# A change to a kernel

A Trainium2 kernel in raw Bass. Each change is traced through the code before it is run; then its result is given, and at the end why.

## The inputs

From the reference program:

~~~python
D_MODEL = 1024
BATCH = 1
SEQ = 512
DEPTH = 1
DEC_BATCH = 1
DEC_SEQ = 512
PAST_LEN = 128
MIX_WIDTH = D_MODEL
MLA_WIDTH = MIX_WIDTH // 2
POOL_WIDTH = MIX_WIDTH - MLA_WIDTH
N_HEADS = 8
QK_NOPE_DIM = 64
QK_ROPE_DIM = 32
QK_HEAD_DIM = QK_NOPE_DIM + QK_ROPE_DIM
V_HEAD_DIM = MLA_WIDTH // N_HEADS
Q_LORA_RANK = D_MODEL // 4
KV_LORA_RANK = D_MODEL // 8
ROPE_THETA = 10000.0
Q_BLOCK = 128
POOL_WINDOWS = (2, 4, 8, 16)
N_POOL_GROUPS = len(POOL_WINDOWS)
POOL_GROUP_DIM = POOL_WIDTH // N_POOL_GROUPS
IN_WIDTH = Q_LORA_RANK + KV_LORA_RANK + QK_ROPE_DIM + POOL_WIDTH
D_FF = 2816
CONV_WIDTH = 3
PLE_DIM = 256
EPS = 1e-6
kernel_name = 'hybrid_mla_pool_encoder'
_drawn_inputs = setup_inputs
def setup_inputs(seed: int = 0) -> dict:
    key = jax.random.key(seed)
    ks = jax.random.split(key, 24)
    f32 = jnp.float32
    def nrm(k, shape, fan_in):
        return jax.random.normal(k, shape, f32) * (fan_in ** -0.5)
    def gain(k, shape):
        return 1.0 + 0.05 * jax.random.normal(k, shape, f32)
    L = DEPTH
    return {
        'x_prompt': jax.random.normal(ks[0], (BATCH, SEQ, D_MODEL), f32),
        'x_sample': jax.random.normal(ks[1], (DEC_BATCH, DEC_SEQ, D_MODEL), f32),
        'p_prompt': jax.random.normal(ks[2], (DEPTH, BATCH, SEQ, PLE_DIM), f32),
        'p_sample': jax.random.normal(ks[3], (DEPTH, DEC_BATCH, DEC_SEQ, PLE_DIM), f32),
        'norm1': gain(ks[4], (L, D_MODEL)),
        'w_in': nrm(ks[5], (L, D_MODEL, IN_WIDTH), D_MODEL),
        'q_a_norm': gain(ks[6], (L, Q_LORA_RANK)),
        'w_q_b': nrm(ks[7], (L, Q_LORA_RANK, N_HEADS, QK_HEAD_DIM), Q_LORA_RANK),
        'kv_a_norm': gain(ks[8], (L, KV_LORA_RANK)),
        'w_kv_b': nrm(ks[9], (L, KV_LORA_RANK, N_HEADS, QK_NOPE_DIM + V_HEAD_DIM), KV_LORA_RANK),
        'pool_w': nrm(ks[10], (L, N_POOL_GROUPS, POOL_GROUP_DIM, POOL_GROUP_DIM), POOL_GROUP_DIM),
        'pool_scale': gain(ks[11], (L, POOL_WIDTH)),
        'w_out': nrm(ks[12], (L, MIX_WIDTH, D_MODEL), MIX_WIDTH),
        'norm2': gain(ks[13], (L, D_MODEL)),
        'w_up': nrm(ks[14], (L, D_MODEL, 2 * D_FF), D_MODEL),
        'conv_w': nrm(ks[15], (L, CONV_WIDTH, 2 * D_FF), CONV_WIDTH),
        'conv_b': 0.02 * jax.random.normal(ks[16], (L, 2 * D_FF), f32),
        'w_down': nrm(ks[17], (L, D_FF, D_MODEL), D_FF),
        'norm3': gain(ks[18], (L, D_MODEL)),
        'w_ple_gate': nrm(ks[19], (L, D_MODEL, D_MODEL), D_MODEL),
        'b_ple_gate': 0.02 * jax.random.normal(ks[20], (L, D_MODEL), f32),
        'w_ple_proj': nrm(ks[21], (L, PLE_DIM, D_MODEL), PLE_DIM),
        'final_norm': gain(ks[22], (D_MODEL,)),
    }
def setup_inputs(seed=0):
    import zlib
    import numpy as np
    out = dict(_drawn_inputs(seed))
    spreads = {}
    factors = {'q_a_norm': 8.0,
     'kv_a_norm': 8.0,
     'conv_b': 18.047,
     'norm3': 200.0,
     'b_ple_gate': 200.0,
     'pool_scale': 8.0,
     'norm2': 6.879,
     'p_prompt': 2.794,
     'p_sample': 2.796,
     'w_ple_gate': 3.976,
     'w_ple_proj': 2.785}
    for name, (base, spread) in spreads.items():
        noise = np.random.default_rng([zlib.crc32(name.encode()), seed]).standard_normal(out[name].shape)
        drawn = base * np.exp(spread * noise) if base else spread * noise
        out[name] = __import__('jax').numpy.asarray(drawn.astype(out[name].dtype))
    for name, factor in factors.items():
        out[name] = (out[name] * factor).astype(out[name].dtype)
    return out
~~~

## The kernel

This version passes the check below. Parts that the changes do not touch are left out, as marked.

~~~python
from contextlib import ExitStack
import numpy as np
import concourse.bass as bass
from concourse import mybir
F32 = mybir.dt.float32
F32R = mybir.dt.float32r
ACT = mybir.ActivationFunctionType
ALU = mybir.AluOpType
AX_X = mybir.AxisListType.X
P = 128
D = 1024
S = 512
NSEQ = 2
KT = D // P
TT = S // P
Q_RANK, KV_RANK, ROPE, NOPE, V_DIM, HEADS = 256, 128, 32, 64, 64, 8
HEAD = NOPE + ROPE
# ... lines 18 to 24 left out
LINE = 16
# ... lines 26 to 29 left out
T_IN, T_POOL, T_ATT, T_OUT = 0, 8, 9, 17
# ... lines 31 to 34 left out
def encoder(nc, x, p_in, w, y, consts):
    with ExitStack() as ctx:
# ... lines 37 to 41 left out
        XT = sb("XT", [P, NSEQ * KT * S])
        XH = sb("XH", [P, NSEQ, KT, S], F32R)
        XL = sb("XL", [P, NSEQ, KT, S], F32R)
        xt = XT[:, :].rearrange("p (s k t) -> p s k t", s=NSEQ, k=KT)
        R = sb("R", [P, NSEQ, S])
        ident = sb("ident", [P, P])
        ones = sb("ones", [P, P])
        WR = sb("WR", [P, 2, KT, P])
        WH = sb("WH", [P, 2, KT, P], F32R)
        WL = sb("WL", [P, 2, KT, P], F32R)
        diag = sb("diag", [P, TT, P])
        edge = sb("edge", [P, 4, 2 * PAD])
        V_COL, R_COL, SSX, NB, RS, RC, FS, FV, FR, HALF, CP = 0, 40, 80, 88, 92, 96, 100, 116, 124, 132, 140
        col = sb("col", [P, LINE * -(-(CP + 32) // LINE)])
        SF = sb("SF", [P, LINE * -(-5124 // LINE)])
# ... lines 57 to 59 left out
        WDHL = sb("WDHL", [P, 2, 2, D], F32R)
        CHL = sb("CHL", [P, 2, 3, NSEQ, S], F32R)
        xtok = [v.rearrange("p (a d) -> p a d", a=TT) for v in (SF[:, 0:TT * D], TL[:, :])]
        prow = XT[:, 8192 - 512:8192 - 128].rearrange("p (a d) -> p a d", a=3)
        SQ = SF[:, 0:1024].rearrange("p (s t) -> p s t", s=NSEQ)
        SQT = SF[:, 1028:1540]
        ub = SF[:, 1540:1540 + 2 * UB].rearrange("p (s t) -> p s t", s=NSEQ)
        w1, w2 = SF[:, 2596:2596 + UB], SF[:, 3124:3124 + UB]
        win = [(w1, w2), (TL[:, D:D + UB], TL[:, 3 * D:3 * D + UB])]
# ... lines 69 to 82 stand in the diff
        GR = SF[:, 4100:5124].rearrange("p (a t) -> p a t", a=2)
        GH, GL = GHL[:, 0, :, 0, :], GHL[:, 1, :, 0, :]
        sq3 = [SF[:, 2052:2564], SF[:, 2564:3076]]
        ptok = TL[:, 0:2048].rearrange("p (s t d) -> p s t d", s=NSEQ, t=TT)
        PLR = SF[:, 3076:3588].rearrange("p (a k m) -> p a k m", a=2, k=2)
        GZ = SF[:, 3588:4612].rearrange("p (a t) -> p a t", a=2)
        GS = [SF[:, 4612:5124], SF[:, 1540:2052]]
        PLH = WDHL[:, 0].rearrange("p k (a m) -> p a k m", m=P)
        PLL = WDHL[:, 1].rearrange("p k (a m) -> p a k m", m=P)
        PH, PL = CHL[:, 0], CHL[:, 1]
        gain_row = TL[:, 0:D]
        OT = TL[:, D:4 * D].rearrange("p (a d) -> p a d", a=3)
        ps = [ctx.enter_context(nc.psum_tensor(f"ps{b}", [P, 512], F32)) for b in range(8)]
# ... lines 96 to 115 left out
        acc_ready, acc_free = sem("acc_ready"), sem("acc_free")
        kr_step, kr_ready, kr_hi, kr_done = sem("kr_step"), sem("kr_ready"), sem("kr_hi"), sem("kr_done")
# ... lines 118 to 121 left out
        q_proj, k_proj, v_proj, v_copied = sem("q_proj"), sem("k_proj"), sem("v_proj"), sem("v_copied")
        q_step, q_rot, qf_ready, q_hi, q_lo = sem("q_step"), sem("q_rot"), sem("qf_ready"), sem("q_hi"), sem("q_lo")
        k_hi, k_lo = sem("k_hi"), sem("k_lo")
        s_ready, max_ready, exp_done, rc_ready, p_norm = (sem(n) for n in (
            "s_ready", "max_ready", "exp_done", "rc_ready", "p_norm"))
        p_tr, pt_ready, o_ready, o_hi, o_lo = (sem(n) for n in ("p_tr", "pt_ready", "o_ready", "o_hi", "o_lo"))
# ... lines 128 to 140 left out
        def slot(n):
            return n % 2
        def f_bank(g):
            return ps[[2, 3, 6, 7, 2, 3, 6, 7, 2, 3, 6, 7, 0, 1, 4, 5][g]]
        def mm3(pe, out, wh, wl, xh, xl, first, last):
            pe.matmul(out, wh, xh, start=first, stop=False)
            pe.matmul(out, wh, xl, start=False, stop=False)
            return pe.matmul(out, wl, xh, start=False, stop=last)
        def split_w_hi(act, n, free, count, cols=KT, base=0):
            if free is not None:
                act.wait_ge(free, count)
            act.activation(WH[:, slot(n), base:cols, :], WR[:, slot(n), base:cols, :], ACT.Copy).then_inc(w_hi, 1)
        def split_w_lo(dve, n, count, cols=KT, base=0):
            dve.wait_ge(w_hi, count + 1)
            dve.tensor_tensor(WL[:, slot(n), base:cols, :], WR[:, slot(n), base:cols, :],
                              WH[:, slot(n), base:cols, :].bitcast(F32), ALU.subtract).then_inc(w_lo, 1)
        def windows(eng, g, s, steps):
# ... lines 158 to 161 left out
            eng.wait_ge(acc_free, 2 * (7 - g) + s + 1)
# ... lines 163 to 183 left out
            eng.tensor_tensor(PD[:, s, g, S - PAD:S], e1, u[:, S:S + PAD], ALU.subtract).then_inc(diff_ready[s], 1)
# ... lines 185 to 189 left out
        def _(sp):
            sp.dma_start(ident[:, :], consts["ident"]).then_inc(ident_in, 16)
# ... lines 192 to 199 left out
            def load_in(n):
                sp.wait_ge(w_lo, n - 1)
                sp.dma_start(WR[:, slot(n), :, :], wtile(w["w_in"][:, cols_in[n]:cols_in[n] + P])).then_inc(win_in[slot(n)], 16)
# ... lines 203 to 209 left out
            for h in (1, 0):
                sp.dma_start(xt_dram[:, h * 4096:(h + 1) * 4096], XT[:, h * 4096:(h + 1) * 4096]).then_inc(xt_spilled[h], 16)
# ... lines 212 to 214 left out
            sp.dma_start(WR[:, slot(T_POOL), 4:8, :], w["pool_w"].rearrange("g c d -> c g d")).then_inc(poolw_in, 16)
            with sp.Fori(0, HEADS // 2) as i:
                sp.wait_ge(w_lo, i * 2 + (T_ATT - 1))
                for k in range(2):
                    sp.dma_start(WR[:, slot(T_ATT), 2 * k:2 * k + 2, 0:HEAD],
                                 w["w_q_b"][k * P:(k + 1) * P, bass.ds(i * 2, 2), :]).then_inc(wq_in, 16)
                sp.wait_ge(w_lo, i * 2 + T_ATT)
                sp.dma_start(WR[:, slot(T_ATT + 1), 0:2, :], w["w_kv_b"][:, bass.ds(i * 2, 2), :]).then_inc(wkv_in, 16)
            for s in range(NSEQ):
                if s == 0:
# ... lines 225 to 231 stand in the diff
                    for c in range(2):
                        n = T_OUT + s * KT + c
                        sp.wait_ge(w_lo, i * 2 + (n - 1))
                        sp.dma_start(WR[:, slot(n), :, :], wtile(w["w_out"][:, bass.ds(i * P * 2 + c * P, P)])).then_inc(ring_in[slot(n)], 16)
            sp.dma_start(ptok[:, 0], p_in[0].rearrange("(t p) d -> p t d", p=P)).then_inc(p_in_sem, 16)
            sp.dma_start(ptok[:, 1], p_in[1].rearrange("(t p) d -> p t d", p=P)).then_inc(p_in_sem, 16)
            def load_up(i, c):
# ... lines 239 to 241 left out
                sp.dma_start(WR[:, slot(n), :, :], wtile(w["w_up"][:, bass.ds(i * 2 * P + f, P)])).then_inc(ring_in[slot(n)], 16)
            def store_g(i, f):
                sp.wait_ge(g_ready, i * 4 + (2 * f + 2))
                sp.dma_start(g_dram[:, bass.ds(i * 4 * S + f * 2 * S, 2 * S)],
# ... lines 246 to 255 left out
            def load_down(s, k, c):
                j = s * FT + c
                sp.wait_ge(w_lo, k + (T_DN + j - 1))
                sp.dma_start(WR[:, slot(T_DN + j), :, :],
                             w["w_down"][bass.ds(k * P + c * P, P), :].rearrange("p (a m) -> p a m", m=P)).then_inc(ring_in[slot(T_DN + j)], 16)
            def load_g(s, k, c, first=False):
# ... lines 262 to 264 left out
                sp.dma_start(GR[:, slot(j), :], g_dram[:, bass.ds(k * 2 * S + (c * 2 * S + s * S), S)]).then_inc(g_in[slot(j)], 16)
# ... lines 266 to 293 left out
            def gate_load(k):
                m, n = k % KT, T_GATE + k
                sp.wait_ge(w_lo, n - 1)
                sp.dma_start(WR[:, slot(n), :, :], wtile(w["w_ple_gate"][:, m * P:(m + 1) * P])).then_inc(ring_in[slot(n)], 16)
# ... lines 298 to 314 left out
        def _(pe):
# ... lines 316 to 339 left out
            def spread(q, bank):
                pe.wait_ge(diag_ready, q + 1)
                pe.matmul(ps[bank][:, :], ones[:, :], diag[:, :, :], start=True, stop=True).then_inc(rb_ready, 1)
            pe.wait_ge(ident_in, 16)
            pe.wait_ge(gains_in, 16 * 7)
            pe.transpose(ps[7][:, 0:NPAR - N1], prow[0:NPAR - N1, 2, :], ident[0:NPAR - N1, 0:NPAR - N1]).then_inc(par_tr, 1)
# ... lines 346 to 350 left out
            pe.transpose(ps[7][:, 88:176], prow[0:88, 1, :], ident[0:88, 0:88]).then_inc(par_tr, 1)
# ... lines 352 to 356 left out
            for n in range(1, 8):
                pe.wait_ge(w_lo, n + 1)
                for s in range(NSEQ):
                    if n >= 2:
                        pe.wait_ge(acc_free, 2 * (n - 2) + s + 1)
# ... lines 362 to 377 left out
                        ins = sums(6, s)
                    ins.then_inc(ss_ready, 1)
                if n == 5:
# ... lines 381 to 387 stand in the diff
                    pe.wait_ge(qf_ready, i * 4 + j)
                    pe.wait_ge(k_lo, i * 4 + j)
                for k in range(2):
                    ins = mm3(pe, ps[0][:, :], WH[:, slot(T_ATT), 2 * k + h, :], WL[:, slot(T_ATT), 2 * k + h, :],
                              CHL[:, 0, k, s, :], CHL[:, 1, k, s, :], k == 0, k == 1)
                ins.then_inc(q_proj, 1)
# ... lines 394 to 442 stand in the diff
                pe.wait_ge(d_lo, q + 1)
                if q >= 2:
                    pe.wait_ge(mix_lo, q - 1)
                ins = mm3(pe, ps[6 + q % 2][:, :], WH[:, slot(T_POOL), 4 + g, :], WL[:, slot(T_POOL), 4 + g, :],
                          XH[:, s, 4 + g, :], XL[:, s, 4 + g, :], True, True)
                ins.then_inc(mix_ready, 1)
            def pair(i, last):
                for u in range(4 * TT):
                    if u % TT == 2:
                        if u // TT < 2:
                            project(i, u // TT + 2)
                        elif not last:
                            project(i + 1, u // TT - 2)
                    turn(i, u)
                    if u + 3 < 4 * TT:
# ... lines 458 to 469 stand in the diff
            pe.wait_ge(v_ready, 3)
            project(0, 0, first=True)
            mix(0)
            mix(1)
# ... lines 474 to 480 stand in the diff
            scores(0, 0, first=True)
            scores(0, 1, first=True)
            scores(0, 2)
# ... lines 484 to 492 stand in the diff
                if not fresh:
# ... lines 494 to 507 stand in the diff
            def up(i, c, fresh=False, seqs=range(NSEQ)):
                n = T_UP + c
                pe.wait_ge(w_lo, i * 4 + (n + 1))
                for s in seqs:
                    if c >= 2:
                        pe.wait_ge(u_ready, i * 8 + 2 * (c - 2) + s + 1)
                    elif not fresh:
                        pe.wait_ge(u_ready, i * 8 + (2 * c + s - 3))
                    for k in range(KT):
                        if fresh and c == 0:
                            pe.wait_ge(x2_lo, s * KT + k + 1)
                        ins = mm3(pe, ps[2 * (c % 2) + s][:, :], WH[:, slot(n), k, :], WL[:, slot(n), k, :],
                                  XH[:, s, k, :], XL[:, s, k, :], k == 0, k == KT - 1)
                    ins.then_inc(up_ready, 1)
            def turn_p(s):
                pe.wait_ge(p_in_sem, 16 * (s + 1))
                for k in range(2):
                    for t in range(TT):
                        ins = pe.transpose(ps[4 + 2 * s + k][:, t * P:(t + 1) * P], ptok[:, s, t, k * P:(k + 1) * P], ident[:, :])
                    ins.then_inc(p_tr_ready, 1)
            def down(s, q, c, first=False, last=False):
# ... lines 529 to 531 left out
                for m in range(KT):
                    if first and s:
# ... lines 534 to 627 left out
        def _(act):
# ... lines 629 to 638 left out
            def x_unit(u):
                s, f = divmod(u, KT)
                act.wait_ge(x_tr, u + 1)
                act.activation(XH[:, s, f, :], ps[4 + u % 3][:, :], ACT.Copy, scale=par[:, N1 + f:N1 + f + 1]).then_inc(x_hi, 1)
            def squares(s):
                for t in range(TT):
# ... lines 645 to 647 left out
                    act.activation(SF[:, 4096:5120], xtok[s][:, t, :], ACT.Square,
                                   accum_out=col[:, SSX + s * TT + t:SSX + s * TT + t + 1]).then_inc(x_sq, 1)
# ... lines 650 to 662 left out
            def copy_r(q, bank):
                act.wait_ge(rb_ready, q + 1)
                act.activation(R[:, q % 2, :], ps[bank][:, :], ACT.Copy).then_inc(r_copied, 1)
            copy_r(B_X, 4)
            copy_r(B_X + 1, 5)
            def c_split(c, s):
                act.activation(CHL[:, 0, c, s, :], cs[:, c, s, :], ACT.Copy).then_inc(c_hi, 1)
            for n in range(8):
                if n + 2 < 8:
                    act.wait_ge(win_in[slot(n)], 16 * ((n + 2) // 2 + 1))
                    split_w_hi(act, n + 2, acc_ready, 2 * (n + 1))
                elif n + 2 == T_POOL:
                    act.wait_ge(poolw_in, 16)
                    split_w_hi(act, T_POOL, acc_ready, 2 * (n + 1), base=4)
                if n == 0:
# ... lines 678 to 684 stand in the diff
                        c_split(2, s)
                if n == 6:
                    for c in range(2):
                        for s in range(NSEQ):
                            act.wait_ge(c_applied, 2 + 2 * c + s + 1)
                            c_split(c, s)
            act.wait_ge(rot_done, 4)
            split_w_hi(act, T_ATT, acc_ready, 16, cols=4)
# ... lines 693 to 727 stand in the diff
                        exponent(i, u + 2)
                    elif not last:
                        exponent(i + 1, u + 2 - 4 * TT)
                    turned(i, u)
                    if u % TT == 2:
                        if u // TT < 2:
                            k_split(i, u // TT + 2)
                        elif not last:
                            k_split(i + 1, u // TT - 2)
                    if u % TT == 3:
                        if u // TT < 2:
# ... lines 739 to 746 stand in the diff
                        else:
                            act.wait_ge(rot_done, i * 2 + 6)
                        split_w_hi(act, T_ATT, q_proj, i * 4 + 4, cols=KT if last else 4)
                    if u == 8:
                        if last:
                            act.wait_ge(ring_in[slot(T_OUT + 1)], 16)
# ... lines 753 to 762 stand in the diff
                act.activation(XH[:, s, 4 + g, :], PD[:, s, g, :], ACT.Copy).then_inc(d_hi, 1)
            def mix_split(q):
                g, s = 3 - q // 2, q % 2
                act.wait_ge(mix_ready, q + 1)
                act.activation(XH[:, s, 4 + g, :], ps[6 + q % 2][:, :], ACT.Copy,
# ... lines 768 to 774 left out
            mix_split(0)
            mix_split(1)
            k_split(0, 1)
# ... lines 778 to 795 stand in the diff
            def x_hi_of(s, m, g, done):
                act.activation(XH[:, s, bass.ds(m, 1), :], xt[:, s, bass.ds(m, 1), :], ACT.Copy,
                               scale=par[:, bass.ds(g + m, 1)]).then_inc(done, 1)
            for s in range(NSEQ):
                with act.Fori(0, KT // 4) as i:
# ... lines 801 to 806 left out
            with act.Fori(0, KT) as m:
# ... lines 808 to 811 left out
            def convolve(i, c):
                f, val = divmod(c, 2)
                for s in range(NSEQ):
# ... lines 815 to 818 left out
                    elif f or not isinstance(i, int) or i:
# ... lines 820 to 840 left out
            for s in range(NSEQ):
                for k in range(2):
                    act.wait_ge(p_tr_ready, 2 * s + k + 1)
                    act.activation(PH[:, k, s, :], ps[4 + 2 * s + k][:, :], ACT.Copy).then_inc(p_hi, 1)
            def g_split(q, j):
                act.wait_ge(g_in[slot(j)], q * 8 + 16 * (j // 2 + 1))
                act.activation(GH[:, slot(j), :], GR[:, slot(j), :], ACT.Copy).then_inc(g_hi, 1)
# ... lines 848 to 879 left out
            def ple_hi(k, free, count):
                act.wait_ge(ple_in[k % 2], 16 * (k // 2 + 1))
                act.wait_ge(free, count)
                act.activation(PLH[:, k % 2], PLR[:, k % 2], ACT.Copy).then_inc(pl_hi, 1)
# ... lines 884 to 893 left out
            def finish(tiles):
                for t in tiles:
                    for h in range(2):
# ... lines 897 to 900 left out
                        act.activation(SQ[:, h, :], f_bank(g)[:, :], ACT.Square,
                                       accum_out=col[:, FS + g:FS + g + 1]).then_inc(f_sq, 1)
# ... lines 903 to 919 left out
        def _(dve):
            def f32(v):
                return v.bitcast(F32)
            dve.memset(ones[:, :], 1.0).then_inc(consts_set, 1)
            dve.memset(col[:, HALF:HALF + 8], -0.5).then_inc(consts_set, 1)
# ... lines 925 to 927 left out
            def x_unit(u):
# ... lines 929 to 931 left out
                dve.scalar_tensor_tensor(XL[:, s, f, :], ps[4 + u % 3][:, :], par[:, N1 + f:N1 + f + 1],
                                         f32(XH[:, s, f, :]), ALU.mult, ALU.subtract).then_inc(x_split, 1)
# ... lines 934 to 944 left out
            def diagonal(q, cols):
                dve.wait_ge(col_ready, cols)
# ... lines 947 to 960 left out
            def times_r(n, s, out):
                dve.wait_ge(r_copied, s + 1)
                dve.wait_ge(acc_ready, 2 * n + s + 1)
                return dve.tensor_tensor(out, ps[2 * (n % 2) + s][:, :], R[:, s, :], ALU.mult).then_inc(acc_free, 1)
            chained = 0
            for n in range(8):
                if n == 0:
                    split_w_lo(dve, 2, 2)
                    for s in range(NSEQ):
                        kr = (w1, w2)[s][:, 0:S]
                        times_r(n, s, kr)
                        dve.wait_ge(acc_free, s + 1)
                        if s:
                            dve.wait_ge(kr_ready, s)
                        dve.tensor_tensor(SQT[NOPE:HEAD, :], kr[HEAD:P, :], tab_k[HEAD:P, :], ALU.mult).then_inc(kr_step, 1)
                        dve.tensor_tensor(SQ[NOPE:HEAD, s, :], kr[NOPE:HEAD, :], tab_k[NOPE:HEAD, :], ALU.mult).then_inc(kr_step, 1)
                        dve.wait_ge(kr_step, 2 * s + 2)
                        dve.tensor_tensor(SQ[NOPE:HEAD, s, :], SQ[NOPE:HEAD, s, :], SQT[NOPE:HEAD, :], ALU.add).then_inc(kr_ready, 1)
# ... lines 979 to 985 stand in the diff
                    if n == 1:
                        dve.wait_ge(xt_spilled[1], 16)
                    for s in range(NSEQ):
                        times_r(n, s, cs[:, c, s, :])
                        dve.wait_ge(acc_free, 2 * n + s + 1)
                else:
# ... lines 992 to 995 left out
                    if n == 7:
                        split_w_lo(dve, T_ATT, T_ATT, cols=4)
                        split_w_lo(dve, T_ATT + 1, T_ATT + 1, cols=2)
# ... lines 999 to 1005 left out
                if n == 2:
                    dve.wait_ge(ss_ready, 1)
                    mean(col[:, V_COL + 8:V_COL + 16], ps[6][:, 0:8], KV_RANK, v_ready)
# ... lines 1009 to 1011 left out
                if n == 4:
# ... lines 1013 to 1016 left out
                    for s in range(NSEQ):
                        dve.wait_ge(c_hi, s + 1)
                        dve.tensor_tensor(CHL[:, 1, 2, s, :], cs[:, 2, s, :], f32(CHL[:, 0, 2, s, :]), ALU.subtract).then_inc(c_lo, 1)
                    dve.wait_ge(ss_ready, 2)
                    mean(col[:, V_COL + 16:V_COL + 24], ps[6][:, 0:8], Q_RANK, v_ready)
                if n == 5:
                    diagonal(B_Q + 1, 3)
                if n == 6:
# ... lines 1025 to 1029 left out
                    for c in range(2):
                        for s in range(NSEQ):
                            dve.wait_ge(c_hi, 2 + 2 * c + s + 1)
                            dve.tensor_tensor(CHL[:, 1, c, s, :], cs[:, c, s, :], f32(CHL[:, 0, c, s, :]),
                                              ALU.subtract).then_inc(c_lo, 1)
                if n in (4, 5):
                    chained = windows(dve, 7 - n, 0, chained)
                if n == 4:
# ... lines 1038 to 1044 stand in the diff
                dve.wait_ge(q_step, i * 4 + j + 1)
                dve.wait_ge(qf_ready, i * 4 + j + 1)
# ... lines 1047 to 1057 stand in the diff
                dve.tensor_reduce(col[:, NB + u % 4:NB + u % 4 + 1], ps[2 + u % 2][:, :], AX_X, ALU.max,
                                  negate=True).then_inc(max_ready, 1)
            def normalise(i, u):
# ... lines 1061 to 1074 stand in the diff
                    if u + 2 < 4 * TT:
                        maximum(i, u + 2)
                    elif not last:
                        maximum(i + 1, u + 2 - 4 * TT)
                    if u % TT == 0:
                        if u // TT < 3:
                            lows(i, u // TT + 1)
                        elif not last:
                            lows(i + 1, 0)
                    if u % TT == 2:
                        if u // TT < 2:
# ... lines 1086 to 1099 stand in the diff
                dve.scalar_tensor_tensor(XL[:, s, 4 + g, :], ps[6 + q % 2][:, :], par[:, PSC + g:PSC + g + 1],
                                         f32(XH[:, s, 4 + g, :]), ALU.mult, ALU.subtract).then_inc(mix_lo, 1)
            rotate(0, 0)
            lows(0, 0)
            mix_low(0)
            mix_low(1)
            rotate(0, 1)
            windows(dve, 0, 0, chained)
            for q in range(2, 6):
                mix_low(q)
            maximum(0, 0)
# ... lines 1111 to 1119 stand in the diff
                                         f32(XH[:, s, bass.ds(m, 1), :]), ALU.mult, ALU.subtract).then_inc(done, 1)
            for s in range(NSEQ):
                for h in range(2):
                    dve.wait_ge(xt_back[2 * s + h], 16)
                with dve.Fori(0, KT // 4) as i:
                    for c in range(4):
                        k = s * KT + c
                        dve.wait_ge(wo_ready, i * 4 + (k + 1))
                        dve.tensor_tensor(xt[:, s, bass.ds(i * 4 + c, 1), :], xt[:, s, bass.ds(i * 4 + c, 1), :], ps[c][:, :],
# ... lines 1129 to 1132 left out
            with dve.Fori(0, KT) as m:
                x_lo_of(1, m, N2, x2_hi, m + (KT + 1), x2_lo)
            dve.wait_ge(ss_ready, 3)
            mean(col[:, V_COL + 24:V_COL + 32], ps[6][:, 0:8], D, v_ready)
# ... lines 1137 to 1142 left out
            def scaled(i, c, s):
# ... lines 1144 to 1147 left out
                dve.tensor_tensor(U[:, s, 1:S + 1], ps[2 * (c % 2) + s][:, :], R[:, s, :], ALU.mult).then_inc(u_ready, 1)
# ... lines 1149 to 1178 left out
            for s in range(NSEQ):
                for k in range(2):
                    dve.wait_ge(p_hi, 2 * s + k + 1)
                    dve.tensor_tensor(PL[:, k, s, :], ps[4 + 2 * s + k][:, :], f32(PH[:, k, s, :]), ALU.subtract).then_inc(p_lo, 1)
            def g_low(q, j):
                dve.wait_ge(g_hi, q + (j + 1))
                dve.tensor_tensor(GL[:, slot(j), :], GR[:, slot(j), :], f32(GH[:, slot(j), :]), ALU.subtract).then_inc(g_lo, 1)
# ... lines 1186 to 1198 left out
            def x3_low(k):
                s, m = divmod(k, KT)
                dve.wait_ge(x3_hi, k + 1)
                dve.scalar_tensor_tensor(XL[:, s, m, :], xt[:, s, m, :], par[:, N3 + m:N3 + m + 1], f32(XH[:, s, m, :]),
                                         ALU.mult, ALU.subtract).then_inc(x3_lo, 1)
# ... lines 1204 to 1222 left out
            def ple_low(k):
                dve.wait_ge(pl_hi, k + 1)
                dve.tensor_tensor(PLL[:, k % 2], PLR[:, k % 2], f32(PLH[:, k % 2]), ALU.subtract).then_inc(pl_lo, 1)
            def gate(k):
# ... lines 1227 to 1231 left out
                dve.tensor_tensor(GZ[:, c, :], ps[c][:, :], R[:, s, :], ALU.mult).then_inc(gz_ready, 1)
# ... lines 1233 to 1241 left out
            def finish(tiles):
                def stats(t):
                    dve.wait_ge(f_sq, 2 * t + 2)
                    dve.tensor_tensor(col[:, FV + t:FV + t + 1], col[:, FS + 2 * t:FS + 2 * t + 1],
                                      col[:, FS + 2 * t + 1:FS + 2 * t + 2], ALU.add).then_inc(f_sum, 1)
# ... lines 1247 to 1249 left out
                for t in tiles:
# ... lines 1251 to 1255 left out
                    for h in range(2):
                        cols = slice(h * S, (h + 1) * S)
                        dve.scalar_tensor_tensor(OT[:, t % 3, cols], f_bank(2 * t + h)[:, :],
                                                 col[:, FR + t:FR + t + 1], gain_row[:, cols], ALU.mult, ALU.mult).then_inc(f_out, 1)
# ... lines 1260 to 1283 left out
        def _(pool):
            def rot_columns(n, k):
# ... lines 1286 to 1288 left out
                pool.tensor_copy(WR[:, slot(n), 0:k, HEAD + q:P], WR[:, slot(n), 0:k, NOPE:NOPE + q]).then_inc(rot_done, 1)
            def root(q, n, count):
                pool.wait_ge(v_ready, count)
                pool.tensor_tensor(col[:, R_COL + 4 * q:R_COL + 4 * q + n], col[:, V_COL + 4 * q:V_COL + 4 * q + n],
                                   col[:, HALF:HALF + n], ALU.pow).then_inc(col_ready, 1)
# ... lines 1294 to 1298 left out
            for s in range(NSEQ):
                pool.wait_ge(acc_free, 2 + s + 1)
                pool.tensor_tensor(SQ[:, s, :], cs[:, 2, s, :], cs[:, 2, s, :], ALU.mult).then_inc(sq_ready, 1)
            root(B_KV, 8, 2)
            for s in range(NSEQ):
                pool.wait_ge(acc_free, 6 + s + 1)
                pool.tensor_tensor(SQ[:, s, :], cs[:, 0, s, :], cs[:, 0, s, :], ALU.mult).then_inc(sq_part, 1)
# ... lines 1306 to 1309 left out
                pool.tensor_tensor(SQ[:, s, :], SQ[:, s, :], SQT, ALU.add).then_inc(sq_ready, 1)
# ... lines 1311 to 1318 left out
            rot_columns(T_ATT, 4)
            def diff_low(q):
                g, s = 3 - q // 2, q % 2
                pool.wait_ge(d_hi, q + 1)
                pool.tensor_tensor(XL[:, s, 4 + g, :], PD[:, s, g, :], XH[:, s, 4 + g, :].bitcast(F32), ALU.subtract).then_inc(d_lo, 1)
# ... lines 1324 to 1328 left out
            for i in range(1, HEADS // 2):
                pool.wait_ge(wq_in, i * 32 + 32)
                rot_columns(T_ATT, 4)
            def squares(s, m, ready, count, done):
                pool.wait_ge(ready, count)
                pool.tensor_tensor(SQT, xt[:, s, bass.ds(m, 1), :], xt[:, s, bass.ds(m, 1), :], ALU.mult).then_inc(sq_mul, 1)
# ... lines 1335 to 1340 stand in the diff
                with pool.Fori(0, KT) as m:
                    squares(s, m, x2_ready, m + (s * KT + 1), m + (s * KT + 1))
            root(B_X2, 8, 4)
            def place_taps(i, first=False):
                if not first:
                    pool.wait_ge(conv_done, i * 8)
                pool.tensor_copy(col[:, CP:CP + 16].rearrange("p (k f) -> p k f", f=2),
                                 par[:, 0:N1].rearrange("p (k f) -> p k f", f=FT)[:, :, bass.ds(i * 2, 2)]).then_inc(cp_ready, 1)
            place_taps(0, first=True)
            with pool.Fori(1, NPAIR) as i:
                place_taps(i)
            pool.wait_ge(g_ready, 4 * NPAIR)
            pool.memset(SQ[:, :, :], 0.0).then_inc(sq_zero, 1)
            pool.wait_ge(sq_zero, 2)
            for k in range(NSEQ * KT):
                s = k // KT
                pool.wait_ge(x3_sq, k + 1)
                pool.tensor_tensor(SQ[:, s, :], SQ[:, s, :], sq3[k % 2], ALU.add).then_inc(sq_sum, 1)
# ... lines 1359 to 1361 left out
            for t in range(NSEQ * TT):
                pool.wait_ge(f_v, t + 1)
                pool.tensor_tensor(col[:, FR + t:FR + t + 1], col[:, FV + t:FV + t + 1], col[:, HALF:HALF + 1],
# ... lines 1365 to 1396 left out
~~~

## The check

Each version is built for the chip and then run in the instruction-level simulator with its race detector on. The run must end, and the outputs must be finite and agree with the reference within bounds. A version can fail by a data race, a semaphore race, a deadlock, NaN or inf, wrong values, a read of memory that it has not written, or a refusal by the build. The simulator fills memory that was never written with NaN and refuses most reads of bytes that still belong to an earlier tile.

## Change 1, to the kernel above

~~~diff
--- before.py
+++ after.py
@@ -69,14 +69,14 @@
         tab_q, tab_k = SF[:, 4096:4608], SF[:, 4608:5120]
         PD = XT[:, 0:4096].rearrange("p (s g t) -> p s g t", s=NSEQ, g=4)
         cs = XT[:, 4096:7168].rearrange("p (c s t) -> p c s t", c=3, s=NSEQ)
-        PT = XT[:, 0:4096].rearrange("p (a k q) -> p a k q", a=2, k=TT)
-        PB = XT[:, 4096:6144].rearrange("p (a k) -> p a k", a=4)
-        VB = XT[:, 6144:7168].rearrange("p (k d) -> p k d", d=P)
-        QF = XT[:, 7168:8192].rearrange("p (a t) -> p a t", a=2)
+        PT = XT[:, :].rearrange("p (a k q) -> p a k q", a=4, k=TT)
+        PB = [SF[:, 0:512], SF[:, 512:1024], SF[:, 4608:5120], diag[:, :, :].rearrange("p t q -> p (t q)")]
+        VB = SF[:, 1540:3588].rearrange("p (a k d) -> p a k d", a=2, d=P)
+        QF = R
         QTMP = SQT
         QH, QL = GHL[:, 0], GHL[:, 1]
-        KH = WDHL[:, 0].rearrange("p h (s t) -> p h s t", s=NSEQ)
-        KL = WDHL[:, 1].rearrange("p h (s t) -> p h s t", s=NSEQ)
+        KH = WDHL[:, 0].rearrange("p s (h t) -> p s h t", h=2)
+        KL = WDHL[:, 1].rearrange("p s (h t) -> p s h t", h=2)
         U = SF[:, 0:1028].rearrange("p (s t) -> p s t", s=NSEQ)
         C = SF[:, 1028:2052].rearrange("p (s t) -> p s t", s=NSEQ)
         SG = SF[:, 2052:4100].rearrange("p (f s t) -> p f s t", f=2, s=NSEQ)
@@ -225,7 +225,7 @@
                     for n in range(T_OUT, T_OUT + 4):
                         sp.wait_ge(w_lo, n - 1)
                         sp.dma_start(WR[:, slot(n), :, :], wtile(w["w_out"][:, (n - T_OUT) * P:(n - T_OUT + 1) * P])).then_inc(ring_in[slot(n)], 16)
-                    sp.wait_ge(o_lo, 2 * HEADS)
+                    sp.wait_ge(o_lo, HEADS)
                     for q in range(4):
                         sp.dma_start(XT[:, q * 2048:(q + 1) * 2048], xt_dram[:, q * 2048:(q + 1) * 2048]).then_inc(xt_back[q], 16)
                 with sp.Fori(0 if s else 2, KT // 2) as i:
@@ -381,7 +381,7 @@
                     pe.wait_ge(c_applied, 2)
                     spread(B_Q, 4)
             def project(i, j, first=False):
-                h, s = divmod(j, 2)
+                s, h = divmod(j, 2)
                 if j == 0:
                     pe.wait_ge(w_lo, i * 2 + (T_ATT + 2))
                 if not first:
@@ -394,49 +394,52 @@
                 ins = mm3(pe, ps[1][:, :], WH[:, slot(T_ATT + 1), h, :], WL[:, slot(T_ATT + 1), h, :],
                           CHL[:, 0, 2, s, :], CHL[:, 1, 2, s, :], True, True)
                 ins.then_inc(k_proj, 1)
-            def values():
-                for s in range(NSEQ):
-                    for t in range(TT):
-                        tok = slice(t * P, (t + 1) * P)
-                        o = ps[4 + s][:, t * P:(t + 1) * P]
-                        vh = WH[:, slot(T_ATT + 1), 0:2, NOPE:P]
-                        vl = WL[:, slot(T_ATT + 1), 0:2, NOPE:P]
-                        pe.matmul(o, CHL[:, 0, 2, s, tok], vh, start=True, stop=False)
-                        pe.matmul(o, CHL[:, 0, 2, s, tok], vl, start=False, stop=False)
-                        ins = pe.matmul(o, CHL[:, 1, 2, s, tok], vh, start=False, stop=True)
-                    ins.then_inc(v_proj, 1)
+            def values(i, s):
+                bank = 7 if i else 4 + s
+                if i:
+                    pe.wait_ge(v_copied, i * 2 + s)
+                for t in range(TT):
+                    tok = slice(t * P, (t + 1) * P)
+                    o = ps[bank][:, t * P:(t + 1) * P]
+                    vh = WH[:, slot(T_ATT + 1), 0:2, NOPE:P]
+                    vl = WL[:, slot(T_ATT + 1), 0:2, NOPE:P]
+                    pe.matmul(o, CHL[:, 0, 2, s, tok], vh, start=True, stop=False)
+                    pe.matmul(o, CHL[:, 0, 2, s, tok], vl, start=False, stop=False)
+                    ins = pe.matmul(o, CHL[:, 1, 2, s, tok], vh, start=False, stop=True)
+                ins.then_inc(v_proj, 1)
             def scores(i, u, first=False):
                 j, t = divmod(u, TT)
-                h, s = divmod(j, 2)
+                s, h = divmod(j, 2)
                 if t == 0:
                     pe.wait_ge(q_lo, i * 4 + j + 1)
                     pe.wait_ge(k_lo, i * 4 + j + 1)
                 if not first:
                     pe.wait_ge(exp_done, i * 16 + u - 1)
                 tok = slice(t * P, (t + 1) * P)
-                ins = mm3(pe, ps[2 + u % 2][:, :], QH[0:HEAD, h, s, tok], QL[0:HEAD, h, s, tok],
-                          KH[0:HEAD, h, s, :], KL[0:HEAD, h, s, :], True, True)
+                ins = mm3(pe, ps[2 + u % 2][:, :], QH[0:HEAD, s, h, tok], QL[0:HEAD, s, h, tok],
+                          KH[0:HEAD, s, h, :], KL[0:HEAD, s, h, :], True, True)
                 ins.then_inc(s_ready, 1)
             def turn(i, u):
                 pe.wait_ge(p_norm, i * 16 + u + 1)
-                if u < 2:
-                    pe.wait_ge(v_copied, i * 2 + u + 1)
+                if i == 0 and u < 2:
+                    pe.wait_ge(v_copied, u + 1)
                 else:
                     pe.wait_ge(pt_ready, i * 16 + u - 1)
                 for k in range(TT):
-                    ins = pe.transpose(ps[4 + u % 2][:, k * P:(k + 1) * P], PB[:, u % 4, k * P:(k + 1) * P], ident[:, :])
+                    ins = pe.transpose(ps[4 + u % 2][:, k * P:(k + 1) * P], PB[u % 4][:, k * P:(k + 1) * P], ident[:, :])
                 ins.then_inc(p_tr, 1)
-            def weigh(i, j, k):
-                h, s = divmod(j, 2)
-                if k == 0:
-                    pe.wait_ge(pt_ready, i * 16 + TT * (j + 1))
-                    if j >= 2:
-                        pe.wait_ge(o_lo, i * 4 + j - 1)
-                    elif j == 0:
-                        pe.wait_ge(v_copied, i * 2 + 2)
-                ins = pe.matmul(ps[6 + j % 2][h * V_DIM:(h + 1) * V_DIM, :], VB[:, s * TT + k, h * V_DIM:(h + 1) * V_DIM],
-                                PT[:, j % 2, k, :], start=(k == 0), stop=(k == TT - 1))
-                if k == TT - 1:
+            def weigh(i, s, ks):
+                if ks[0] == 0:
+                    pe.wait_ge(pt_ready, i * 16 + 8 * (s + 1))
+                    pe.wait_ge(v_copied, i * 2 + s + 1)
+                    if i or s:
+                        pe.wait_ge(o_lo, i * 2 + s)
+                for k in ks:
+                    for h in range(2):
+                        cols = slice(h * V_DIM, (h + 1) * V_DIM)
+                        ins = pe.matmul(ps[6][cols, :], VB[:, i % 2, s * TT + k, cols], PT[:, 2 * s + h, k, :],
+                                        start=(k == 0), stop=(k == TT - 1))
+                if ks[-1] == TT - 1:
                     ins.then_inc(o_ready, 1)
             def mix(q):
                 g, s = 3 - q // 2, q % 2
@@ -458,12 +461,12 @@
                         scores(i, u + 3)
                     elif not last:
                         scores(i + 1, u + 3 - 4 * TT)
-                    if u >= TT:
-                        weigh(i, u // TT - 1, u % TT)
-                for k in range(TT):
-                    weigh(i, 3, k)
-                if not last:
-                    values()
+                    if i and u in (2, 5):
+                        weigh(i - 1, 1, (0, 1) if u == 2 else (2, 3))
+                    if u in (10, 13):
+                        weigh(i, 0, (0, 1) if u == 10 else (2, 3))
+                    if u in (11, 14) and not last:
+                        values(i + 1, 0 if u == 11 else 1)
             pe.wait_ge(c_lo, 6)
             pe.wait_ge(kr_done, 4)
             pe.wait_ge(acc_free, 14)
@@ -474,7 +477,8 @@
             project(0, 1)
             mix(2)
             mix(3)
-            values()
+            for s in range(NSEQ):
+                values(0, s)
             mix(4)
             mix(5)
             pe.wait_ge(acc_free, 16)
@@ -484,9 +488,8 @@
             mix(6)
             mix(7)
             pe.wait_ge(mix_lo, 8)
-            with pe.Fori(0, HEADS // 2 - 1) as i:
-                pair(i, False)
-            pair(HEADS // 2 - 1, True)
+            for i in range(HEADS // 2):
+                pair(i, i == HEADS // 2 - 1)
             def out_tile(s, i, c, fresh=False, first=False):
                 n = T_OUT + s * KT + c
                 pe.wait_ge(w_lo, i * 4 + (n + 1))
@@ -494,14 +497,15 @@
                     pe.wait_ge(x2_ready, i * 4 + (s * KT + c - 3))
                 for e, k in enumerate([4, 5, 6, 7, 0, 1, 2, 3]):
                     if first and k == 0:
-                        pe.wait_ge(o_lo, 4 * 3)
-                    if first and k == 3:
-                        pe.wait_ge(o_lo, 4 * 4)
+                        weigh(HEADS // 2 - 1, 1, range(TT))
+                        pe.wait_ge(o_lo, HEADS - 1)
                     ins = mm3(pe, ps[c][:, :], WH[:, slot(n), k, :], WL[:, slot(n), k, :],
                               XH[:, s, k, :], XL[:, s, k, :], e == 0, e == KT - 1)
                 ins.then_inc(wo_ready, 1)
+            pe.wait_ge(qf_ready, 2 * HEADS)
             for m in range(KT):
                 out_tile(0, m // 4, m % 4, fresh=m < 4, first=m == 0)
+            pe.wait_ge(o_lo, HEADS)
             with pe.Fori(0, KT // 4) as i:
                 for c in range(4):
                     out_tile(1, i, c)
@@ -678,7 +682,7 @@
                     for s in range(NSEQ):
                         act.wait_ge(kr_ready, s + 1)
                         for h in range(2):
-                            act.activation(KH[NOPE:HEAD, h, s, :], SQ[NOPE:HEAD, s, :], ACT.Copy).then_inc(kr_hi, 1)
+                            act.activation(KH[NOPE:HEAD, s, h, :], SQ[NOPE:HEAD, s, :], ACT.Copy).then_inc(kr_hi, 1)
                 if n == 4:
                     for s in range(NSEQ):
                         act.wait_ge(c_applied, s + 1)
@@ -693,35 +697,34 @@
             act.wait_ge(wkv_in, 16)
             split_w_hi(act, T_ATT + 1, acc_ready, 16, cols=2)
             def k_split(i, j):
-                h, s = divmod(j, 2)
+                s, h = divmod(j, 2)
                 act.wait_ge(k_proj, i * 4 + j + 1)
-                act.activation(KH[0:NOPE, h, s, :], ps[1][0:NOPE, :], ACT.Copy).then_inc(k_hi, 1)
+                act.activation(KH[0:NOPE, s, h, :], ps[1][0:NOPE, :], ACT.Copy).then_inc(k_hi, 1)
             def q_split(i, j):
-                h, s = divmod(j, 2)
+                s, h = divmod(j, 2)
                 act.wait_ge(q_rot, i * 4 + j + 1)
-                act.activation(QH[0:HEAD, h, s, :], QF[0:HEAD, j % 2, :], ACT.Copy).then_inc(q_hi, 1)
-            def values(i):
-                for s in range(NSEQ):
-                    act.wait_ge(v_proj, i * 2 + s + 1)
-                    act.activation(VB[:, s * TT:(s + 1) * TT, :], ps[4 + s][:, :].rearrange("p (k d) -> p k d", k=TT),
-                                   ACT.Copy).then_inc(v_copied, 1)
+                act.activation(QH[0:HEAD, s, h, :], QF[0:HEAD, j % 2, :], ACT.Copy).then_inc(q_hi, 1)
+            def values(i, s):
+                act.wait_ge(v_proj, i * 2 + s + 1)
+                if i >= 2:
+                    act.wait_ge(o_ready, 2 * (i - 1))
+                act.activation(VB[:, i % 2, s * TT:(s + 1) * TT, :],
+                               ps[7 if i else 4 + s][:, :].rearrange("p (k d) -> p k d", k=TT), ACT.Copy).then_inc(v_copied, 1)
             def exponent(i, u):
                 act.wait_ge(max_ready, i * 16 + u + 1)
-                act.activation(PB[:, u % 4, :], ps[2 + u % 2][:, :], ACT.Exp,
+                act.activation(PB[u % 4], ps[2 + u % 2][:, :], ACT.Exp,
                                bias=col[:, NB + u % 4:NB + u % 4 + 1],
                                accum_out=col[:, RS + u % 4:RS + u % 4 + 1]).then_inc(exp_done, 1)
             def turned(i, u):
                 j, t = divmod(u, TT)
                 act.wait_ge(p_tr, i * 16 + u + 1)
-                if t == 0 and j >= 2:
-                    act.wait_ge(o_ready, i * 4 + j - 1)
-                act.activation(PT[:, j % 2, :, t * P:(t + 1) * P],
+                if t == 0 and i:
+                    act.wait_ge(o_ready, 2 * (i - 1) + j // 2 + 1)
+                act.activation(PT[:, j, :, t * P:(t + 1) * P],
                                ps[4 + u % 2][:, :].rearrange("p (k q) -> p k q", k=TT), ACT.Copy).then_inc(pt_ready, 1)
-            def output(i, j):
-                h, s = divmod(j, 2)
-                act.wait_ge(o_ready, i * 4 + j + 1)
-                act.activation(XH[h * V_DIM:(h + 1) * V_DIM, s, bass.ds(i, 1), :],
-                               ps[6 + j % 2][h * V_DIM:(h + 1) * V_DIM, :], ACT.Copy).then_inc(o_hi, 1)
+            def output(i, s):
+                act.wait_ge(o_ready, i * 2 + s + 1)
+                act.activation(XH[:, s, i, :], ps[6][:, :], ACT.Copy).then_inc(o_hi, 1)
             def pair(i, last):
                 for u in range(4 * TT):
                     if u + 2 < 4 * TT:
@@ -739,8 +742,12 @@
                             q_split(i, u // TT + 2)
                         elif not last:
                             q_split(i + 1, u // TT - 2)
-                    if u in (8, 12):
-                        output(i, (u - 8) // TT)
+                    if u == 6 and i:
+                        output(i - 1, 1)
+                    if u == 14:
+                        output(i, 0)
+                    if u in (12, 15) and not last:
+                        values(i + 1, 0 if u == 12 else 1)
                     if u == 7:
                         if last:
                             act.wait_ge(ring_in[slot(T_OUT)], 16)
@@ -753,10 +760,8 @@
                         else:
                             act.wait_ge(wkv_in, i * 16 + 32)
                         split_w_hi(act, T_ATT + 1, k_proj, i * 4 + 4, cols=KT if last else 2)
-                output(i, 2)
-                output(i, 3)
-                if not last:
-                    values(i + 1)
+                if last:
+                    output(i, 1)
             def diff_hi(q):
                 g, s = 3 - q // 2, q % 2
                 act.wait_ge(diff_ready[s], 4 - g)
@@ -778,18 +783,18 @@
             q_split(0, 1)
             mix_split(2)
             mix_split(3)
-            values(0)
             diff_hi(6)
             diff_hi(7)
+            for s in range(NSEQ):
+                values(0, s)
             mix_split(4)
             mix_split(5)
             exponent(0, 0)
             exponent(0, 1)
             mix_split(6)
             mix_split(7)
-            with act.Fori(0, HEADS // 2 - 1) as i:
-                pair(i, False)
-            pair(HEADS // 2 - 1, True)
+            for i in range(HEADS // 2):
+                pair(i, i == HEADS // 2 - 1)
             def ring_hi(n, more, free, count):
                 act.wait_ge(ring_in[slot(n)], more * 8 + 16 * ((n - T_OUT) // 2 + 1))
                 split_w_hi(act, n, free, count)
@@ -979,7 +984,7 @@
                     for s in range(NSEQ):
                         for h in range(2):
                             dve.wait_ge(kr_hi, 2 * s + h + 1)
-                            dve.tensor_tensor(KL[NOPE:HEAD, h, s, :], SQ[NOPE:HEAD, s, :], f32(KH[NOPE:HEAD, h, s, :]),
+                            dve.tensor_tensor(KL[NOPE:HEAD, s, h, :], SQ[NOPE:HEAD, s, :], f32(KH[NOPE:HEAD, s, h, :]),
                                               ALU.subtract).then_inc(kr_done, 1)
                 elif n < 4:
                     c = (2, 0, 1)[n - 1]
@@ -1038,7 +1043,7 @@
                     diagonal(B_Q, 3)
             def rotate(i, j):
                 dve.wait_ge(q_proj, i * 4 + j + 1)
-                if not isinstance(i, int) or i or j:
+                if i or j:
                     dve.wait_ge(q_rot, i * 4 + j)
                 dve.tensor_tensor(QF[0:HEAD, j % 2, :], ps[0][0:HEAD, :], tab_q[0:HEAD, :], ALU.mult).then_inc(q_step, 1)
                 dve.tensor_tensor(QTMP[NOPE:HEAD, :], ps[0][HEAD:P, :], tab_q[HEAD:P, :], ALU.mult).then_inc(qf_ready, 1)
@@ -1047,11 +1052,11 @@
                 dve.tensor_tensor(QF[NOPE:HEAD, j % 2, :], QF[NOPE:HEAD, j % 2, :], QTMP[NOPE:HEAD, :],
                                   ALU.add).then_inc(q_rot, 1)
             def lows(i, j):
-                h, s = divmod(j, 2)
+                s, h = divmod(j, 2)
                 dve.wait_ge(k_hi, i * 4 + j + 1)
-                dve.tensor_tensor(KL[0:NOPE, h, s, :], ps[1][0:NOPE, :], f32(KH[0:NOPE, h, s, :]), ALU.subtract).then_inc(k_lo, 1)
+                dve.tensor_tensor(KL[0:NOPE, s, h, :], ps[1][0:NOPE, :], f32(KH[0:NOPE, s, h, :]), ALU.subtract).then_inc(k_lo, 1)
                 dve.wait_ge(q_hi, i * 4 + j + 1)
-                dve.tensor_tensor(QL[0:HEAD, h, s, :], QF[0:HEAD, j % 2, :], f32(QH[0:HEAD, h, s, :]),
+                dve.tensor_tensor(QL[0:HEAD, s, h, :], QF[0:HEAD, j % 2, :], f32(QH[0:HEAD, s, h, :]),
                                   ALU.subtract).then_inc(q_lo, 1)
             def maximum(i, u):
                 dve.wait_ge(s_ready, i * 16 + u + 1)
@@ -1061,14 +1066,11 @@
                 dve.wait_ge(exp_done, i * 16 + u + 1)
                 dve.reciprocal(col[:, RC + u % 4:RC + u % 4 + 1], col[:, RS + u % 4:RS + u % 4 + 1]).then_inc(rc_ready, 1)
                 dve.wait_ge(rc_ready, i * 16 + u + 1)
-                dve.tensor_scalar(PB[:, u % 4, :], PB[:, u % 4, :], col[:, RC + u % 4:RC + u % 4 + 1], None,
+                dve.tensor_scalar(PB[u % 4], PB[u % 4], col[:, RC + u % 4:RC + u % 4 + 1], None,
                                   ALU.mult).then_inc(p_norm, 1)
-            def output(i, j):
-                h, s = divmod(j, 2)
-                rows = slice(h * V_DIM, (h + 1) * V_DIM)
-                dve.wait_ge(o_hi, i * 4 + j + 1)
-                dve.tensor_tensor(XL[rows, s, bass.ds(i, 1), :], ps[6 + j % 2][rows, :],
-                                  f32(XH[rows, s, bass.ds(i, 1), :]), ALU.subtract).then_inc(o_lo, 1)
+            def output(i, s):
+                dve.wait_ge(o_hi, i * 2 + s + 1)
+                dve.tensor_tensor(XL[:, s, i, :], ps[6][:, :], f32(XH[:, s, i, :]), ALU.subtract).then_inc(o_lo, 1)
             def pair(i, last):
                 for u in range(4 * TT):
                     normalise(i, u)
@@ -1086,14 +1088,16 @@
                             rotate(i, u // TT + 2)
                         elif not last:
                             rotate(i + 1, u // TT - 2)
-                    if u in (9, 13):
-                        output(i, (u - 8) // TT)
+                    if u == 7 and i:
+                        output(i - 1, 1)
+                    if u == 15:
+                        output(i, 0)
                     if u == 9:
                         split_w_lo(dve, T_ATT, i * 2 + (T_ATT + 2), cols=KT if last else 4)
                     if u == 9:
                         split_w_lo(dve, T_ATT + 1, i * 2 + (T_ATT + 3), cols=KT if last else 2)
-                output(i, 2)
-                output(i, 3)
+                if last:
+                    output(i, 1)
             def mix_low(q):
                 g, s = 3 - q // 2, q % 2
                 dve.wait_ge(mix_hi, q + 1)
@@ -1111,9 +1115,8 @@
             maximum(0, 1)
             mix_low(6)
             mix_low(7)
-            with dve.Fori(0, HEADS // 2 - 1) as i:
-                pair(i, False)
-            pair(HEADS // 2 - 1, True)
+            for i in range(HEADS // 2):
+                pair(i, i == HEADS // 2 - 1)
             def x_lo_of(s, m, g, hi, count, done):
                 dve.wait_ge(hi, count)
                 dve.scalar_tensor_tensor(XL[:, s, bass.ds(m, 1), :], xt[:, s, bass.ds(m, 1), :], par[:, bass.ds(g + m, 1)],
@@ -1335,6 +1338,7 @@
                 pool.wait_ge(sq_mul, done)
                 pool.tensor_tensor(SQ[:, s, :], SQ[:, s, :], SQT, ALU.add).then_inc(sq_sum, 1)
                 pool.wait_ge(sq_sum, done)
+            pool.wait_ge(p_tr, 8 * HEADS)
             pool.memset(SQ[:, :, :], 0.0).then_inc(sq_zero, 1)
             pool.wait_ge(sq_zero, 1)
             for s in range(NSEQ):
~~~

### Trace

1. The diff, hunk by hunk.
- Views: PT becomes four blocks over XT[0:8192]. PB becomes SF[0:512], SF[512:1024], SF[4608:5120] and `diag`. VB is SF[1540:3588], two deep. QF is R. KH/KL are indexed s,h.
- SP: the reload of XT waits `o_lo` at HEADS.
- PE: j decodes as s,h; `values(i, s)` uses bank 7 for i>0; `weigh(i, s, ks)` does both heads in ps[6]; the pairs are unrolled; the last weigh moves into the first out_tile.
- ACT: k/q splits s,h; `values(i, s)`; `turned` into PT[:, j]; `output` on 128 rows; diff_hi(6), diff_hi(7) moved ahead of values(0).
- DVE: the same decode and output, unrolled.
- Pool: a wait on `p_tr` at 64 before the SQ memset.

2. Shapes. PT: 4·4·512 = 8192, the whole of XT. VB: 2·8·128 = 2048, and 1540+2048 = 3588. `diag` is 4·128 = 512 floats. R is 2·512, the shape QF had. WDHL[:, 0] is [P,2,1024], split (h t) = 2·512. No tensor grows.

3. Does every K/Q user agree on s,h? kr writes `KH[NOPE:HEAD, s, h, :]` from SQ[.., s]. k_split, lows, q_split and scores decode `s, h = divmod(j, 2)`; project takes weight column h and CHL of s. The index j=2s+h still names one block throughout, so the write-after-read distances of the old order carry over by j.

4. SF[0:1024] under PB[0], PB[1]. The last earlier users are kr and the squared sums. DVE's own SQ reads precede `maximum`, and Pool's SQ writes precede the sums through sq_ready. Ordered.

5. SF[4608:5120] is tab_k, printed as read only in the kr block at n=0 on DVE. exponent(0,2) waits a much later DVE increment. tab_q at 4096:4608 stays apart, and rotate keeps using it.

6. `diag` as PB[3]. The readers are `spread` matmuls, ahead of scores(0,3) on PE, and matmuls complete in order by the Trainium skill's TensorE page. exponent(0,3) waits max_ready 4 behind that. A later diagonal write on DVE comes after wo_ready, hence after p_tr 64. That write must cover all of `diag`, off-diagonal entries included; its lines are left out. No printed memset of `diag` exists, and the spread sums whole columns.

7. VB over ub, w1, w2 (1540:3652). ACT's values(0) now follows diff_hi(6) and diff_hi(7), each waiting `diff_ready[s]` at 4-0=4, given by the final window instruction of g=0 for s=0 and s=1. VB[0] covers 1540:2564, inside ub; VB[1] starts at 2564 and is written later still. Could the move block? windows(dve,0,0) sits after rotate(0,1), which needs q_proj 2 and q_rot 1; neither depends on v_copied. PE's mix(4) needs mix_lo 3, after those windows, again without values. ACT only passes the wait later. Pool's window lines are partly left out; nothing printed there waits on v_copied. No cycle.

8. QF over R. times_r reads R on DVE before rotate(0,0) on DVE, with acc_free and q_proj waits between. copy_r for the x2 factors comes after attention. Any omitted Pool read of R cannot be judged. In the loop, rotate waits `q_rot` and lows reads QF[j%2] after q_hi, at the old distances.

9. PT. Blocks 0 and 1 replace PD space; PE waits mix_lo 8 before any turn, so every diff_low read is past. Blocks 2 and 3 cover cs and prow; c_lo 6 was waited. Reuse: turned(i, 4j) waits `2 * (i - 1) + j // 2 + 1`. For i=1: j=0 needs 1 (weigh(0,0)); j=2 needs 2 (weigh(0,1), PE u=5 of pair 1), while ACT is at u=8. For i=3: 5 and 6. Each is exactly the previous reader.

10. values(2,s) waits o_ready 2, the end of weigh(0,1), done at pair 1 u=5, and runs at u=12 for s=0 and u=15 for s=1. VB[1] for i=1 has no earlier weigh.

11. Bank 7. values(1,0) waits v_copied 2, (1,1) waits 3, (3,1) waits 7. mix(7) left bank 7 before mix_lo 8. ACT copies values(i+1,0) at u=12; PE needs that at u=14. ACT at u=12 needs p_tr of u=12 and max of u=14, whose scores went out at PE u=11. It advances.

12. Weights for values(i+1). project(i+1,0) at u=10 waits w_lo for both tiles, and values comes at 11 and 14. The overwrite of slot T_ATT+1 waits k_proj i·4+4 (project(i,3), PE u=6 of pair i), which follows values(i,1) from the pair before. Good.

13. Bank 6. weigh(0,0): pt_ready 8, v_copied 1. weigh(0,1) in pair 1 u=2: pt_ready 16, v_copied 2, o_lo 1, given by DVE at pair 0 u=15 after ACT u=14. weigh(1,0): o_lo 2, given at pair 1 u=7, before u=10. Do the two interleaved groups clear each other's bits? The PSUM page of the Trainium skill puts the zero region at bank × written quadrants. Head 0 writes partitions 0–63, head 1 writes 64–127, so the starts touch separate quadrants.

14. Do turn's banks 4 and 5 still have a guard? For i=0, u<2: v_copied u+1. For i=1, u=0: pt_ready 15, which is the copy of u=14, the last user of bank 4. For u=1: 16. Correct. PB[u%4] is rewritten by exponent(u+2), after turned(u-1) saw p_tr u, and turn(u-2) is covered.

15. Tail. PE waits qf_ready 16; 4 pairs × 4 gives 16. out_tile(0,0) writes bank 0 after rotate. Bank 1 was freed by k_lo 16 and banks 2 and 3 by p_norm 64. At k==0 weigh(3,1) waits pt_ready 64, v_copied 8, o_lo 7; DVE gives 7 at u=15. The tile then reads XH[:,0,3], which is output 7. Sequence 1 tiles wait o_lo 8. ACT's output(3,1) waits o_ready 8, which PE reaches inside that first tile, past w_lo 18, split at u=9, and the waits of weigh(3,1). x2_ready needs xt_back, which needs o_lo 8. No cycle.

16. Reload of XT: o_lo 8 implies o_ready 8, so every PT read is past. Pool's memset of SQ: p_tr 64 covers PB[0], PB[1] and the last QTMP use.

17. Output operands: ps[6] to XH[:, s, i, :] on 128 rows; heads 2i+h sit in rows 64h, the old placement. One PSUM input plus one SBUF input on DVE is legal. `i` is now a Python int everywhere these helpers use it, so plain indexing and `if i` are valid.

18. Weighing. Every reused byte found has a wait with the right count. The riskiest new access is VB over the window scratch, closed by diff_hi(6) and diff_hi(7) placed before values(0). What remains open is omitted code: full writes of `diag`, and other readers of R. The forecast is a pass.

Verdict before the run: it passes the check (chance of passing: 85 in 100).

### Result

The version failed with a data race.

~~~text
RaceCondition: Single-core race (core 0)
WRITE(R) without proper synchronization with prior op READ(R) which is DVE instruction #139, but this WRITE is only synchronized with DVE instructions through #138.
Prior Instruction I-5577 : DVE TensorTensor wait:S[acc_ready]>=15 out=[dt.float32@SF_set+1548:[[5136, 128], [1, 512]]] in=[dt.float32@ps2_set:[[512, 128], [1, 512]], dt.float32@R_set:[[1024, 128], [1, 512]]] op=AluOpType.mult  update:S[acc_free]++1
Current Instruction I-5583 : DVE TensorTensor wait:S[q_proj]>=1 out=[dt.float32@R_set:[[1024, 96], [1, 512]]] in=[dt.float32@ps0_set:[[512, 96], [1, 512]], dt.float32@SF_set+4096:[[5136, 96], [1, 512]]] op=AluOpType.mult  update:S[q_step]++1
~~~

## Trying a fix

The message names a DVE write of `R` (wait `q_proj` at 1, output 96 rows) against a DVE read of `R` (wait `acc_ready` at 15). The write is the first instruction of `rotate(0, 0)`; the read is `times_r(7, 0)`, since 2*7+0+1 = 15. `QF = R` set this off. The write's only wait is `q_proj`; on PE, `project(0, 0)` follows waits for `acc_free` 14 and `w_lo` 11. Step 8 credited queue order and those waits, but neither covers count 15 or 16. A repair must wait for both reads: `times_r(7, 1)` reads the half that `rotate(0, 1)` overwrites. Waiting for `acc_free` 16 once in `rotate(0, 0)` covers both and holds only DVE, whereas PE would delay the projection.

~~~diff
--- before.py
+++ after.py
@@ -1046,4 +1046,6 @@
                 if i or j:
                     dve.wait_ge(q_rot, i * 4 + j)
+                else:
+                    dve.wait_ge(acc_free, 16)
                 dve.tensor_tensor(QF[0:HEAD, j % 2, :], ps[0][0:HEAD, :], tab_q[0:HEAD, :], ALU.mult).then_inc(q_step, 1)
                 dve.tensor_tensor(QTMP[NOPE:HEAD, :], ps[0][HEAD:P, :], tab_q[HEAD:P, :], ALU.mult).then_inc(qf_ready, 1)
~~~

Eight rounds of two `times_r` calls give `acc_free` 16, all on DVE ahead of `rotate(0, 0)`, so the wait can be met and orders both reads of `R` before either half is overwritten. No memory or bank is added. The remaining risk is a second fault behind this one, in left-out lines: a partial write of `diag`, or window scratch under `VB` used after `diff_ready`. The printed orders elsewhere hold, so a pass is likely. Chance of passing: 83 in 100.

The patched version passed the check.

The pass confirms that the added wait satisfies the check; the patched version was not run on a chip. It cures the fault: DVE now waits for its own reads of `R`. Count 15 would serve `rotate(0, 0)`. That a repair "must wait for both reads" there is too strong: `rotate(0, 1)` waits for `q_rot` at 1, which a DVE instruction after both reads gives, and the message's "through #138" suggests that such an increment covers all earlier DVE instructions. So 16 gives up a little freedom; 15 was not run. PE's wait before `project` could carry 16 instead.

## Why change 1 failed

The deciding rule is the message's: program order on DVE does not count as ordering, so a wait or an explicit drain must cover the read before DVE overwrites its bytes. Before the change these lines needed no such wait, since `QF` lay in `XT`, apart from `R`.

On a chip, harm is unlikely (not run). The Trainium skill calls VectorE's queue strict FIFO, and the same-engine danger it measures is a read after a write, removed by one intervening DVE op. Here the order is read then write, and the ids leave room for ops between. The checker is stricter than that page.

The trace in hindsight. Step 8 went wrong: "times_r reads R on DVE before rotate(0,0) on DVE, with acc_free and q_proj waits between." It named the right pair but never set a number against either wait. PE's `pe.wait_ge(acc_free, 16)` comes only after `project(0, 1)`, and the printed `windows(dve, 0, 0, chained)`, which also waits on `acc_free`, stands after both rotates.

Step 8's "at the old distances" is true, as it says, in the loop, but it says nothing about the first trip over a new buffer. Step 18's "Every reused byte found has a wait with the right count" repeats the error of step 8. The wait counts of steps 9, 10 and 13 hold.

Step 14 misnames one buffer: `exponent(u+2)` rewrites `PB[(u+2)%4]`, not `PB[u%4]`; its last reader is `turn(u-2)`, which the wait does cover. The trace named no second fault, and the patched version met none in the check.

To carry over. When a scratch view is moved onto a buffer with earlier readers, take the semaphore value that the last read or, for a compute read, a later compute instruction on its engine gives, and check that the waits at or before the first write reach it, even when both run on DVE; a chain through another engine carries, beyond that engine's own compute, only what that engine had waited for, directly or through others.
